# A change to a kernel

A Trainium2 kernel in raw Bass. Each change is traced through the code before it is run; then its result is given, and at the end why.

## The inputs

From the reference program:

~~~python
D_MODEL = 1024
BATCH = 1
SEQ = 1024
DEPTH = 1
DEC_BATCH = 1
DEC_SEQ = 64
PAST_LEN = 512
CHUNK = 64
D_MIX = D_MODEL
POOL_WINDOWS = (2, 4, 8, 16)
POOL_GROUPS = len(POOL_WINDOWS)
POOL_WIDTH = D_MIX // 2
POOL_GROUP_DIM = POOL_WIDTH // POOL_GROUPS
POOL_HIST = max(POOL_WINDOWS) - 1
SB_WIDTH = D_MIX - POOL_WIDTH
SB_HEAD_DIM = 64
SB_HEADS = SB_WIDTH // SB_HEAD_DIM
QBLOCK = 128
N_GROUPS = 4
EXPERTS_PER_GROUP = 4
N_EXPERTS = N_GROUPS * EXPERTS_PER_GROUP
TOP_K = 2
D_EXPERT = D_MODEL // 4
ALPHA = (2 * DEPTH) ** 0.25
BETA = (8 * DEPTH) ** -0.25
LN_EPS = 1e-5
kernel_name = "hybrid_pool_stickbreak_hmoe_stream_step"
_drawn_inputs = setup_inputs
def setup_inputs(seed: int = 0) -> dict:
    key = jax.random.key(seed)
    ks = jax.random.split(key, 24)
    def nrm(k, shape, scale=1.0):
        return jax.random.normal(k, shape, jnp.float32) * scale
    d = D_MODEL
    col_scale = jnp.concatenate([
        jnp.full((POOL_WIDTH,), BETA, jnp.float32),
        jnp.ones((2 * SB_WIDTH,), jnp.float32),
        jnp.full((SB_WIDTH,), BETA, jnp.float32)])
    return {
        'x_prompt': nrm(ks[0], (BATCH, SEQ, d)),
        'x_sample': nrm(ks[1], (DEC_BATCH, DEC_SEQ, d)),
        'c_prompt': nrm(ks[2], (BATCH, d)),
        'c_sample': nrm(ks[3], (DEC_BATCH, d)),
        'cache_k': nrm(ks[4], (DEPTH, DEC_BATCH, PAST_LEN, SB_HEADS, SB_HEAD_DIM)),
        'cache_v': nrm(ks[5], (DEPTH, DEC_BATCH, PAST_LEN, SB_HEADS, SB_HEAD_DIM), BETA),
        'state_pool': nrm(ks[6], (DEPTH, DEC_BATCH, POOL_HIST, POOL_WIDTH), BETA),
        'w_mod': nrm(ks[7], (DEPTH, d, 6 * d), 0.1 * d ** -0.5),
        'b_mod': nrm(ks[8], (DEPTH, 6 * d), 0.02),
        'w_in': nrm(ks[9], (DEPTH, d, POOL_WIDTH + 3 * SB_WIDTH), d ** -0.5) * col_scale,
        'w_pool': nrm(ks[10], (DEPTH, POOL_GROUPS, POOL_GROUP_DIM, POOL_GROUP_DIM), POOL_GROUP_DIM ** -0.5),
        'pool_scale': 1.0 + nrm(ks[11], (DEPTH, POOL_WIDTH), 0.1),
        'w_out': nrm(ks[12], (DEPTH, D_MIX, d), BETA * D_MIX ** -0.5),
        'ln1_g': 1.0 + nrm(ks[13], (DEPTH, d), 0.05),
        'ln1_b': nrm(ks[14], (DEPTH, d), 0.02),
        'ln2_g': 1.0 + nrm(ks[15], (DEPTH, d), 0.05),
        'ln2_b': nrm(ks[16], (DEPTH, d), 0.02),
        'w_group': nrm(ks[17], (DEPTH, d, N_GROUPS), d ** -0.5),
        'b_group': nrm(ks[18], (DEPTH, N_GROUPS), 0.01),
        'w_router': nrm(ks[19], (DEPTH, d, N_EXPERTS), d ** -0.5),
        'b_router': nrm(ks[20], (DEPTH, N_EXPERTS), 0.01),
        'w_up': nrm(ks[21], (DEPTH, N_EXPERTS, d, 2 * D_EXPERT), d ** -0.5),
        'w_down': nrm(ks[22], (DEPTH, N_EXPERTS, D_EXPERT, d), BETA * D_EXPERT ** -0.5),
    }
def setup_inputs(seed=0):
    import zlib
    import numpy as np
    out = dict(_drawn_inputs(seed))
    spreads = {}
    factors = {'cache_k': 5.884,
     'cache_v': 2.904,
     'state_pool': 3.453,
     'ln2_b': 2.859,
     'b_group': 6.268,
     'b_router': 26.479}
    for name, (base, spread) in spreads.items():
        noise = np.random.default_rng([zlib.crc32(name.encode()), seed]).standard_normal(out[name].shape)
        drawn = base * np.exp(spread * noise) if base else spread * noise
        out[name] = __import__('jax').numpy.asarray(drawn.astype(out[name].dtype))
    for name, factor in factors.items():
        out[name] = (out[name] * factor).astype(out[name].dtype)
    return out
~~~

## The kernel

This version passes the check below. Parts that the changes do not touch are left out, as marked.

~~~python
from contextlib import ExitStack, contextmanager
import concourse.bass as bass
from concourse import mybir
ALU = mybir.AluOpType
ACT = mybir.ActivationFunctionType
AX_X = mybir.AxisListType.X
F32 = mybir.dt.float32
F32R = mybir.dt.float32r
BF16 = mybir.dt.bfloat16
I32 = mybir.dt.int32
P = 128
D = 1024
KC = D // P
SEQ, DEC = 1024, 64
NT = SEQ + DEC
PT = SEQ // P
TILES = PT + 1
# ... lines 18 to 23 left out
HIST = 15
EPS = 1e-5
ALPHA = 2.0 ** 0.25
FC = 16
CH = [(0, 364), (364, 364), (728, 360)]
GROUPS = [(0, 4), (4, 8), (8, 9)]
NG, EPG, NE = 4, 4, 16
# ... lines 31 to 38 left out
def one_room(nc, ctx, shape, *tensors):
    out = []
    for n, (name, dt) in enumerate(tensors):
        guard = nc.sbuf_tensor(name, shape, dt)
        if n < len(tensors) - 1:
            out.append(guard.__enter__())
            guard.__exit__(None, None, None)
        else:
            out.append(ctx.enter_context(guard))
    return out
# ... lines 49 to 59 left out
def turns(eng, count, per):
    before = {t: t.n for t in per}
# ... lines 62 to 65 left out
    for t, by in per.items():
        assert t.n - before[t] == by, (t.sem, t.n - before[t], by)
        t.turns = 0
        t.n = before[t] + by * count
def build(nc, x_prompt, x_sample, c_prompt, c_sample, cache_k, cache_v, state_pool,
# ... lines 71 to 79 left out
    with ExitStack() as outer:
        def osb(name, shape, dt=F32):
            return outer.enter_context(nc.sbuf_tensor(name, shape, dt))
        ident = osb("ident", [P, P])
        psum = outer.enter_context(nc.psum_tensor("psum", [P, 8, 512], F32))
# ... lines 85 to 87 left out
        gates = osb("gates", [P, TILES, 2])
        with ExitStack() as mid:
            proj = mid.enter_context(nc.sbuf_tensor("proj", [P, FC, NT], F32))
# ... lines 91 to 99 left out
def block_a(nc, ident, mhalf, psum, proj, utail, mod_d, x_prompt, x_sample, c_prompt, c_sample,
            w_mod, b_mod, w_in, state_pool):
    with ExitStack() as ctx:
        def sb(name, shape, dt=F32):
            return ctx.enter_context(nc.sbuf_tensor(name, shape, dt))
        def sem(name):
            return ctx.enter_context(nc.semaphore(name))
# ... lines 107 to 135 left out
        w_loaded = [sem("w_loaded0"), sem("w_loaded1")]
# ... lines 137 to 148 left out
        def _(sp):
# ... lines 150 to 155 left out
            sp.dma_start(stage[0:DEC, 0, :], x_sample[0]).then_inc(x_loaded[2], 16)
            def load_w(m, slot):
                src = w_in[0, :, bass.ds(m * P, P)].rearrange("(k p) c -> p k c", p=P)
                sp.dma_start(w_raw[:, slot, :, :], src).then_inc(w_loaded[slot], 16)
# ... lines 160 to 177 left out
        def _(pool):
            step = Tally(pool_step)
            def then(ins):
                step.inc(ins)
                pool.wait_ge(pool_step, step.n)
# ... lines 183 to 231 left out
            for sec in range(1, SECS):
                pool.wait_ge(mod_copied, sec + 1)
                pool.tensor_tensor(modrow[:, sec, :], modrow[:, sec, :], modb[:, sec, :], ALU.add).then_inc(mod_ready, 1)
# ... lines 235 to 237 left out
        def _(pe):
# ... lines 239 to 243 left out
            for g in range(4):
                last = pe.transpose(psum[:, 6, 16 + 16 * g:16 + 16 * g + HIST], hist[:, g * P:(g + 1) * P], ident[0:HIST, 0:HIST])
            last.then_inc(cT_done, 1)
# ... lines 247 to 293 left out
        def _(act):
            act.sem_inc(proj_copied, 2)
            act.sem_inc(mod_copied, 1)
            for t in range(TILES):
# ... lines 298 to 300 left out
                act.activation(xT[:, :, t * P:t * P + r], src, ACT.Copy).then_inc(xT_copied, 1)
            for k in range(KC):
                act.wait_ge(hn_ready, k + 1)
                act.activation(hn_hi[:, k, :], xT[:, k, :], ACT.Copy).then_inc(hi_ready, 1)
            with act.Fori(0, 2) as h:
                for mm in range(8):
                    slot = mm % 2
                    act.wait_ge(proj_done, h * 8 + mm + 1)
                    for c, (t0, n) in enumerate(CH):
                        cp = act.activation(proj[:, bass.ds(h * 8 + mm, 1), t0:t0 + n].rearrange("p a n -> p (a n)"),
                                            psum[:, 3 * slot + c, 0:n], ACT.Copy)
                    cp.then_inc(proj_copied, 1)
                act.wait_ge(wm_used, h * 8 + 2 * KC)
                act.activation(modrow[:, bass.ds(h + 1, 1), :].rearrange("p a n -> p (a n)"), psum[:, 7, :], ACT.Copy).then_inc(mod_copied, 1)
        @block.vector
        def _(dve):
            step = Tally(a_dve)
            def then(ins):
                step.inc(ins)
                dve.wait_ge(a_dve, step.now)
            dve.wait_ge(cT_done, 1)
            dve.wait_ge(const_ready, 3)
            for b in range(2):
                cp = dve.tensor_copy(cT[:, :, b], psum[:, 6, b * KC:(b + 1) * KC])
            cp.then_inc(cT_ready, 1)
            dve.tensor_copy(ext[:, :, 0:HIST], psum[:, 6, 16:80].rearrange("p (g c) -> p g c", c=16)[:, :, 0:HIST]).then_inc(hist_ready, 1)
            def split(m, slot, loaded, free):
                dve.wait_ge(w_loaded[slot], loaded)
# ... lines 329 to 332 left out
                dve.tensor_tensor(w_lo[:, slot, :, :], w_raw[:, slot, :, :], w_hi[:, slot, :, :].bitcast(F32),
                                  ALU.subtract).then_inc(w_split, 1)
            for g, (lo, hi) in enumerate(GROUPS):
# ... lines 336 to 344 left out
                dve.tensor_scalar(vpe[:, lo:hi], mv[:, lo:hi, 1], EPS, None, ALU.add).then_inc(vpe_ready, 1)
                dve.wait_ge(rstd_ready, g + 1)
                for t, r, x in tiles:
                    dve.tensor_scalar(x[0:r, :], x[0:r, :], mv[0:r, t, 0:1], rstd[0:r, t:t + 1], ALU.subtract, ALU.mult).then_inc(xn_ready, 1)
            dve.wait_ge(modb_loaded, 32)
            for lo, hi, sec in ((64, P, 0), (0, 64, 1), (0, P, 2)):
                dve.tensor_scalar(modb[lo:hi, sec, :], modb[lo:hi, sec, :], 1.0, None, ALU.add).then_inc(modb_one, 1)
            dve.wait_ge(modb_one, 3)
            dve.wait_ge(wm_used, KC)
            dve.tensor_tensor(modrow[:, 0, :], psum[:, 7, :], modb[:, 0, :], ALU.add).then_inc(mod_sum0, 1)
# ... lines 355 to 359 left out
            def low(k):
                dve.wait_ge(hi_ready, k + 1)
                dve.tensor_tensor(hn_lo[:, k, :], xT[:, k, :], hn_hi[:, k, :].bitcast(F32), ALU.subtract).then_inc(lo_ready, 1)
# ... lines 363 to 390 left out
def block_b(nc, ident, mhalf, psum, proj, utail, logits, mod_d, x1_d, hn2_d, x_prompt, x_sample,
# ... lines 392 to 394 left out
    nu = len(units)
    with ExitStack() as ctx:
        def sb(name, shape, dt=F32):
            return ctx.enter_context(nc.sbuf_tensor(name, shape, dt))
        def sem(name):
            return ctx.enter_context(nc.semaphore(name))
# ... lines 401 to 411 left out
        wp = sb("wp", [P, 4, P])
        psc = sb("psc", [P, 4])
# ... lines 414 to 426 left out
        g1s, sc2s, sh2s = [vn_room[:, n * D:(n + 1) * D] for n in range(3)]
# ... lines 428 to 430 left out
        hn2T = left[:, :, :].rearrange("p a b -> p (a b)")[:, 0:D].rearrange("p (k c) -> p k c", c=P)
# ... lines 432 to 435 left out
        w_loaded, wo_loaded, rows_in, kc_loaded = map(sem, ("bw_loaded", "wo_loaded", "rows_in", "kc_loaded"))
# ... lines 437 to 441 left out
        tail_turned, tail_copied = map(sem, ("tail_turned", "tail_copied"))
        old_turned, old_copied = map(sem, ("old_turned", "old_copied"))
        pool_mixed, pool_copied = map(sem, ("pool_mixed", "pool_copied"))
# ... lines 445 to 448 left out
        var_ready, rstd_ready = map(sem, ("var_ready", "b_rstd_ready"))
        n1_ready, x1_mid, x1_ready, n2_ready, hn2_mid, hn2_ready = map(sem, ("n1_ready", "x1_mid", "x1_ready", "n2_ready", "hn2_mid", "hn2_ready"))
        x1_stored = [sem("x1_stored0"), sem("x1_stored1")]
# ... lines 452 to 458 stand in the diff
        def mod_row(dst, b, part):
            return dst, mod_d[b, part * D:(part + 1) * D].partition_broadcast(P)
        @block.sync
        def _(sp):
            sp.dma_start(kc, cache_k[0, 0].rearrange("(s p) h d -> p s (h d)", p=P)).then_inc(kc_loaded, 16)
            sp.dma_start(wp[:, :, :], w_pool[0].rearrange("g c d -> c g d")).then_inc(w_loaded, 16)
            sp.dma_start(psc[:, :], pool_scale[0].rearrange("(g p) -> p g", p=P), allow_slow_non_contiguous=True).then_inc(w_loaded, 16)
            sp.dma_start(v_old[:, :, :], cache_v[0, 0].rearrange("(s p) h d -> p s (h d)", p=P)).then_inc(w_loaded, 16)
            sp.dma_start(wgr[:, :, 0:NG], w_group[0].rearrange("(k p) n -> p k n", p=P)).then_inc(w_loaded, 16)
            sp.dma_start(wgr[:, :, NG:NLOG], w_router[0].rearrange("(k p) n -> p k n", p=P)).then_inc(w_loaded, 16)
            sp.dma_start(blog[:, 0:NG], b_group[0].partition_broadcast(P)).then_inc(w_loaded, 16)
            sp.dma_start(blog[:, NG:NLOG], b_router[0].partition_broadcast(P)).then_inc(w_loaded, 16)
# ... lines 471 to 477 left out
            sp.wait_ge(tail_copied, 2)
            sp.dma_start(pool_prompt[0, 0], tail_st[:, 0, :]).then_inc(out_stored, 16)
            sp.dma_start(pool_sample[0, 0], tail_st[:, 1, :]).then_inc(out_stored, 16)
            sp.dma_start(wo_raw[:, :, :], w_out[0].rearrange("(k p) n -> p k n", p=P)).then_inc(wo_loaded, 16)
# ... lines 482 to 492 left out
            sp.wait_ge(pv_done, nu)
# ... lines 494 to 511 left out
        def _(pool):
# ... lines 513 to 523 left out
            pool.dma_start(spare, zeros[:, None, :].broadcast_to(list(spare.shape))).then_inc(spare_zeroed, 16)
            for j in range(TILES):
# ... lines 526 to 529 left out
                pool.tensor_tensor(res[0:r, s, :], res[0:r, s, :], l1g[0:r, :], ALU.mult).then_inc(x1_mid, 1)
                pool.wait_ge(x1_mid, j + 1)
                pool.tensor_tensor(res[0:r, s, :], res[0:r, s, :], l1b[0:r, :], ALU.add).then_inc(x1_ready, 1)
# ... lines 533 to 537 left out
                scale, shift = (sc2, sh2) if j < PT else (sc2s, sh2s)
                pool.tensor_tensor(hn2[0:r, s, :], hn2[0:r, s, :], scale[0:r, :], ALU.mult).then_inc(hn2_mid, 1)
                pool.wait_ge(hn2_mid, j + 1)
                pool.tensor_tensor(hn2[0:r, s, :], hn2[0:r, s, :], shift[0:r, :], ALU.add).then_inc(hn2_ready, 1)
            pool.wait_ge(spare_zeroed, 16)
        @block.tensor
        def _(pe):
            for t in range(TILES):
# ... lines 546 to 549 left out
                for f in range(4):
                    pe.transpose(psum[0:r, 2 * s, f * P:(f + 1) * P], proj[:, 8 + f, t * P:t * P + r], ident[:, :])
                for f in range(4):
                    mm = pe.transpose(psum[0:r, 2 * s + 1, f * P:(f + 1) * P], proj[:, 12 + f, t * P:t * P + r], ident[:, :])
# ... lines 554 to 559 left out
            pe.wait_ge(k_copied, TILES)
            pe.wait_ge(v_copied, TILES)
            for p in range(PAIRS):
                for s in range(4):
# ... lines 564 to 578 stand in the diff
                r, s = rows(i), u % 2
                if u >= 2:
                    pe.wait_ge(take_ready, u - 1)
                for h in range(2):
                    qT = proj[64 * h:64 * h + 64, 4 + p, i * P:i * P + r]
                    k = k_old[64 * h:64 * h + 64, p, :] if old else proj[64 * h:64 * h + 64, 8 + p, s0:s0 + n]
                    mm = pe.matmul(psum[0:r, 2 * s + h, 0:n], qT, k, start=True, stop=not top)
                if top:
                    for h in range(2):
                        lo = 64 * h if r == DEC else 0
# ... lines 589 to 591 left out
            def turn(u):
                i, p, at, n, *_ = units[u]
# ... lines 594 to 617 left out
            def mix(j):
# ... lines 619 to 623 left out
                if j == 0:
                    pe.wait_ge(take_ready, nu)
# ... lines 626 to 643 left out
                    pe.wait_ge(logits_copied, j)
                for k in range(KC):
                    mm = pe.matmul(psum[0:r, 7, 0:NLOG], hn2T[:, k, 0:r], wgr[:, k, :], start=(k == 0), stop=(k == KC - 1))
                mm.then_inc(logits_done, 1)
# ... lines 648 to 653 stand in the diff
                    values(u - 2)
            for j in range(TILES + 2):
                if j < TILES:
                    mix(j)
# ... lines 658 to 661 left out
        def _(act):
            for t in range(TILES):
                r, s = rows(t), t % 2
                act.wait_ge(kv_turned, t + 1)
# ... lines 666 to 681 stand in the diff
            def sticks(u):
                i, p, at, n, *_ = units[u]
                r, s = rows(i), u % 2
                act.wait_ge(z_done, u + 1)
                if u >= 2:
                    act.wait_ge(a_ready, u - 1)
                act.activation(stay[0:r, s, :, 0:n], psum[0:r, 2 * s:2 * s + 2, 0:n], ACT.Sigmoid, scale=-0.125).then_inc(stay_ready, 1)
# ... lines 689 to 694 stand in the diff
                m = min(P, n)
                for h in range(2):
                    act.wait_ge(a_turned, 2 * u + h + 1)
# ... lines 698 to 700 left out
                    act.activation(aT[0:m, s, h, 0:nb, 0:r], src, ACT.Copy).then_inc(aT_copied, 1)
            def mix_high(j):
# ... lines 703 to 705 left out
                if j == 1:
                    act.wait_ge(a_turned, 2 * nu)
                act.activation(mixin[s][:, 0, :, 0:r], proj[:, 0:KC, j * P:j * P + r], ACT.Copy).then_inc(mix_hi_ready, 1)
            def copy_h(j):
# ... lines 710 to 713 left out
                for half in range(2):
                    src = psum[:, 4 + half, :].rearrange("p (k c) -> p k c", c=P)[:, :, 0:r]
                    cp = act.activation(hn2T[:, 4 * half:4 * half + 4, 0:r], src, ACT.Copy)
                cp.then_inc(h_copied, 1)
            for u in range(nu + 1):
                if u < nu:
# ... lines 720 to 725 stand in the diff
            for j in range(TILES):
                if j + 2 < TILES:
                    mix_high(j + 2)
                copy_h(j)
        @block.vector
        def _(dve):
            step = Tally(b_dve)
            def then(ins):
                step.inc(ins)
                dve.wait_ge(b_dve, step.n)
# ... lines 736 to 740 left out
            def weights(u):
                i, p, at, n, old, s0, top, *_ = units[u]
# ... lines 743 to 746 left out
                for h in range(2):
                    first = 1.0 if top else left[0:r, h, at + n:at + n + 1]
                    w = stay[0:r, s, h, 0:n][:, ::-1]
                    ins = dve.tensor_tensor_scan(left[0:r, h, at:at + n][:, ::-1], w, w, first, ALU.mult, ALU.bypass)
# ... lines 751 to 753 left out
                dve.tensor_tensor(take[0:r, s, :, 0:n], take[0:r, s, :, 0:n], left[0:r, :, at + 1:at + 1 + n], ALU.mult).then_inc(a_ready, 1)
            def copy_att(u):
                i, p = units[u][0:2]
                r = rows(i)
# ... lines 758 to 763 stand in the diff
                dve.tensor_tensor(wo_lo[:, k, :], raw, wo_hi[:, k, :].bitcast(F32), ALU.subtract).then_inc(wo_split, 1)
            def mix_low(j):
                r, s = rows(j), j % 2
                dve.wait_ge(mix_hi_ready, j + 1)
                dve.tensor_tensor(mixin[s][:, 1, :, 0:r], proj[:, 0:KC, j * P:j * P + r], mixin[s][:, 0, :, 0:r].bitcast(F32),
                                  ALU.subtract).then_inc(mix_lo_ready, 1)
            def copy_mix(j):
# ... lines 771 to 777 left out
                dve.tensor_tensor(res[0:r, s, :], psum[0:r, 2 * s:2 * s + 2, :].rearrange("p b n -> p (b n)"), gate[0:r, :],
                                  ALU.mult).then_inc(mix_copied, 1)
            def moments(src, r, j, which):
# ... lines 781 to 784 left out
                dve.tensor_scalar(ve[0:r, which:which + 1], mv1[0:r, 1:2], EPS, None, ALU.add).then_inc(var_ready, 1)
            def residual(j):
# ... lines 787 to 789 left out
                dve.scalar_tensor_tensor(out=res[0:r, s, :], in0=xb[0:r, :], scalar=ALPHA, in1=res[0:r, s, :],
                                         op0=ALU.mult, op1=ALU.add).then_inc(res_ready, 1)
                dve.wait_ge(res_ready, j + 1)
                moments(res[0:r, s, :], r, j, 0)
            def norm1(j):
                r, s = rows(j), j % 2
                dve.wait_ge(rstd_ready, 2 * j + 1)
                dve.tensor_scalar(res[0:r, s, :], res[0:r, s, :], mv1[0:r, 0:1], rs[0:r, 0:1], ALU.subtract, ALU.mult).then_inc(n1_ready, 1)
            def norm2(j):
# ... lines 799 to 803 left out
                dve.tensor_scalar(hn2[0:r, s, :], res[0:r, s, :], mv1[0:r, 0:1], rs[0:r, 1:2], ALU.subtract, ALU.mult).then_inc(n2_ready, 1)
            def copy_logits(j):
                r = rows(j)
# ... lines 807 to 813 stand in the diff
                if u >= 2 and units[u - 2][7]:
                    copy_att(u - 2)
                if u % 2 == 0 and 8 <= u < 8 + 2 * KC:
# ... lines 817 to 833 left out
def block_c(nc, ident, psum, logits, hn2_d, y_d, slots, gates, w_up, w_down):
    with ExitStack() as ctx:
        def sb(name, shape, dt=F32):
            return ctx.enter_context(nc.sbuf_tensor(name, shape, dt))
# ... lines 838 to 850 stand in the diff
        au = sb("au", [P, 2 * DE])
        sg = sb("sg", [P, DE])
        actv = sb("actv", [P, DE])
# ... lines 854 to 856 left out
        yst = outs[:, 0:2, :]
# ... lines 858 to 863 left out
        sel = sb("sel", [P, TILES, NE])
# ... lines 865 to 869 left out
        e12 = [sb("e1", [P, TILES, NE]), sb("e2", [P, TILES, NE])]
        both = sb("both", [P, TILES, NE])
        rank = sb("rank", [P, TILES, NE])
        before = sb("before", [P, TILES + 1, NE])
        cnt = sb("cnt", [P, TILES, NE])
        tri = sb("tri", [P, P])
        ones = sb("ones", [P, P])
        needf = sb("needf", [P, NE])
        needi = sb("needi", [P, NE], I32)
        cum = sb("cum", [P, NE])
        base = sb("base", [P, NE])
        sv = sb("sv", [P, TILES, NE])
        slotf = sb("slotf", [P, TILES, 2])
        posi = sb("posi", [P, TILES, 2], I32)
        posf = sb("posf", [P, TILES, 2])
        stf = sb("stf", [P, TILES, 2])
# ... lines 886 to 898 stand in the diff
        ntile = sb("ntile", [P, 1], I32)
        ntf = sb("ntf", [P, 1])
        ids = sb("ids", [P, TC], I32)
        idst = sb("idst", [P, 2], I32)
        r_const, r_dve, r_exp, r_shift, r_both, r_counts = map(sem, ("r_const", "r_dve", "r_exp", "r_shift", "r_both", "r_counts"))
        oneh_ready, tables_ready, ids_ready = map(sem, ("oneh_ready", "tables_ready", "ids_ready"))
        oneh_used = sem("oneh_used")
        up_loaded = [sem(f"up_loaded{s}") for s in range(NW)]
        down_loaded = [sem(f"down_loaded{s}") for s in range(NW)]
# ... lines 908 to 916 left out
        def wide(ap, n):
            return ap.broadcast_to(list(ap.shape[:-1]) + [n])
        block = ctx.enter_context(nc.Block())
        @block.sync
        def _(sp):
            def load(e, s, last):
                up = w_up[0, bass.ds(e, 1)].rearrange("a (k p) n -> p (a k) n", p=P)
                dn = w_down[0, bass.ds(e, 1)].rearrange("a (k p) n -> p (a k) n", p=P)
                at = s * WE
                if last is not None:
                    sp.wait_ge(up_done, last + 1)
                sp.dma_start(we_raw[:, at:at + UP].rearrange("p (k n) -> p k n", k=KC), up).then_inc(up_loaded[s], 16)
                if last is not None:
                    sp.wait_ge(down_done, last + 1)
                sp.dma_start(we_raw[:, at + UP:at + WE].rearrange("p (k n) -> p k n", k=2), dn).then_inc(down_loaded[s], 16)
# ... lines 932 to 943 left out
        def _(dve):
            step = Tally(r_dve)
            def then(ins):
                step.inc(ins)
                dve.wait_ge(r_dve, step.n)
# ... lines 949 to 957 left out
            dve.tensor_tensor(gsh[:, :, :], G, wide(gmax[:, :, :], NG), ALU.subtract).then_inc(r_shift, 1)
# ... lines 959 to 968 left out
            for c in range(2):
                dve.tensor_tensor(e12[c][:, :, :].rearrange("p t (g e) -> p t g e", g=NG),
                                  goh[:, :, :, None].broadcast_to([P, TILES, NG, EPG]),
                                  oh[c][:, :, None, :].broadcast_to([P, TILES, NG, EPG]), ALU.mult).then_inc(r_dve, 1)
# ... lines 973 to 977 left out
            dve.tensor_tensor(both[:, :, :], e12[0][:, :, :], e12[1][:, :, :], ALU.add).then_inc(r_both, 1)
            dve.wait_ge(r_exp, 2)
            then(dve.tensor_reduce(pg[:, :, :].rearrange("p t a -> p (t a)"), gex[:, :, :], AX_X, ALU.add))
            then(dve.tensor_scalar(l1[:, :, :], l2[:, :, :], 1.0, None, ALU.add))
            then(dve.tensor_tensor(l1[:, :, :], l1[:, :, :], pg[:, :, :], ALU.mult))
            then(dve.reciprocal(gates[:, :, 0:1], l1[:, :, :]))
            then(dve.tensor_tensor(gates[:, :, 1:2], gates[:, :, 0:1], l2[:, :, :], ALU.mult))
            dve.wait_ge(r_counts, 1)
            dve.tensor_copy(rank[:, :, :], psum[:, 6, 0:TILES * NE].rearrange("p (t e) -> p t e", e=NE))
            then(dve.tensor_copy(cnt[:, :, :], psum[:, 7, 0:TILES * NE].rearrange("p (t e) -> p t e", e=NE)))
            for t in range(TILES):
                then(dve.tensor_tensor(before[:, t + 1, :], before[:, t, :], cnt[:, t, :], ALU.add))
            then(dve.tensor_scalar(needi[:, :], before[:, TILES, :], float(P - 1), None, ALU.add))
            then(dve.tensor_scalar(needi[:, :], needi[:, :], 7, None, ALU.logical_shift_right))
            then(dve.tensor_copy(needf[:, :], needi[:, :]))
            then(dve.tensor_tensor_scan(cum[:, :], needf[:, :], needf[:, :], 0.0, ALU.add, ALU.bypass))
            then(dve.tensor_tensor(base[:, :], cum[:, :], needf[:, :], ALU.subtract))
            then(dve.tensor_scalar(base[:, :], base[:, :], float(P), None, ALU.mult))
            then(dve.tensor_tensor(sv[:, :, :], rank[:, :, :], before[:, 0:TILES, :], ALU.add))
            then(dve.tensor_tensor(sv[:, :, :], sv[:, :, :], base[:, None, :].broadcast_to([P, TILES, NE]), ALU.add))
            for c in range(2):
                then(dve.tensor_tensor(sel[:, :, :], sv[:, :, :], e12[c][:, :, :], ALU.mult))
                then(dve.tensor_reduce(slotf[:, :, c], sel[:, :, :], AX_X, ALU.add))
            then(dve.tensor_copy(slots[:, :, :], slotf[:, :, :]))
            then(dve.tensor_scalar(posi[:, :, :], slots[:, :, :], P - 1, None, ALU.bitwise_and))
            then(dve.tensor_copy(posf[:, :, :], posi[:, :, :]))
            then(dve.tensor_scalar(posi[:, :, :], slots[:, :, :], 7, None, ALU.logical_shift_right))
# ... lines 1005 to 1030 stand in the diff
                    dve.wait_ge(loaded[s], turn * 16 + 16)
                    a, b = s * WE + lo, s * WE + hi
                    raw = we_raw[:, a:b]
                    dve.tensor_copy(we_hi[:, a:b], raw).then_inc(wh_ready, 1)
                    dve.wait_ge(wh_ready, e * 2 + (n + 1))
                    dve.tensor_tensor(we_lo[:, a:b], raw, we_hi[:, a:b].bitcast(F32), ALU.subtract).then_inc(ready, 1)
            with dve.Fori(0, NE // NW) as i:
                for s in range(NW):
                    split(i * NW + s, s, i)
            for e in range(NE // NW * NW, NE):
                split(e, e % NW, e // NW)
        @block.gpsimd
        def _(pool):
            pool.iota(tiota[:, :], [[1, TC]], base=0, channel_multiplier=0, allow_small_or_imprecise_dtypes=True).then_inc(r_const, 1)
            pool.iota(ciota[:, :], [[1, P]], base=0, channel_multiplier=0, allow_small_or_imprecise_dtypes=True).then_inc(r_const, 1)
            pool.iota(tokid[:, :], [[P, TILES]], base=0, channel_multiplier=1, allow_small_or_imprecise_dtypes=True).then_inc(r_const, 1)
            pool.iota(prio[:, :], [[-1, 4]], base=4, channel_multiplier=0, allow_small_or_imprecise_dtypes=True).then_inc(r_const, 1)
            pool.memset(before[:, 0, :], 0.0).then_inc(r_const, 1)
# ... lines 1049 to 1052 left out
            pool.wait_ge(ids_ready, 1)
            def name_tokens(t, s, turned):
                if turned is not None:
                    pool.wait_ge(x_turned, turned)
                pool.tensor_copy(idst[:, s:s + 1], ids[:, bass.ds(t, 1)]).then_inc(idst_ready, 1)
            def gather(s):
                pool.indirect_dma_start(xg[:, s, :], None, hn2_d, bass.IndirectOffsetOnAxis(idst[:, s:s + 1], 0)).then_inc(gathered[s], 16)
            def low_x(t, s, up):
# ... lines 1061 to 1063 left out
                pool.tensor_tensor(x_lo[:, s, :, :], xf, x_hi[:, s, :, :].bitcast(F32), ALU.subtract).then_inc(x_ready, 1)
            def low_act(t, used, gathers=True):
# ... lines 1066 to 1070 left out
                pool.tensor_tensor(at_lo[:, :, :], atf[:, :, :], at_hi[:, :, :].bitcast(F32), ALU.subtract).then_inc(at_ready, 1)
            def gate_act(t, turned):
                pool.wait_ge(au_copied, t + 1)
                pool.tensor_tensor(sg[:, :], au[:, 0:DE], sg[:, :], ALU.mult).then_inc(act_mid, 1)
# ... lines 1075 to 1077 left out
                pool.tensor_tensor(actv[:, :], sg[:, :], au[:, DE:2 * DE], ALU.mult).then_inc(act_ready, 1)
# ... lines 1079 to 1106 left out
        def _(act):
# ... lines 1108 to 1112 left out
            def copy_x(t, s, up, low):
# ... lines 1114 to 1120 left out
                act.activation(xf, src, ACT.Copy).then_inc(x_copied, 1)
            def copy_act(t, used, low):
# ... lines 1123 to 1128 left out
                act.activation(atf[:, :, :], src, ACT.Copy).then_inc(at_copied, 1)
            def swish(t, free):
# ... lines 1131 to 1134 left out
                act.activation(au[:, :], psum[:, 2, :], ACT.Copy).then_inc(au_copied, 1)
            def copy_y(t, s, stored):
# ... lines 1137 to 1140 left out
                act.activation(yst[:, s, :], psum[:, 4:6, :].rearrange("p b n -> p (b n)"), ACT.Copy,
                               scale=gate).then_inc(y_copied, 1)
            def store_y(t, s):
                act.wait_ge(y_copied, t + 1)
                act.dma_start(y_d[bass.ds(t * P, P), :], yst[:, s, :]).then_inc(y_stored[s], 16)
            act.wait_ge(ids_ready, 2)
# ... lines 1147 to 1170 left out
        def _(pe):
# ... lines 1172 to 1174 left out
            pe.wait_ge(r_const, 7)
            pe.matmul(psum[:, 6, 0:TILES * NE], tri[:, :], both[:, :, :].rearrange("p t e -> p (t e)"), start=True, stop=True)
            pe.matmul(psum[:, 7, 0:TILES * NE], ones[:, :], both[:, :, :].rearrange("p t e -> p (t e)"), start=True, stop=True).then_inc(r_counts, 1)
            for t in range(TILES):
# ... lines 1179 to 1185 stand in the diff
            def turn_x(t, s, count, copied):
                pe.wait_ge(gathered[s], count)
                if copied is not None:
                    pe.wait_ge(x_copied, copied)
                for k in range(KC):
                    mm = pe.transpose(psum[:, k // 4, (k % 4) * P:(k % 4 + 1) * P], xg[:, s, k * P:(k + 1) * P], ident[:, :])
                mm.then_inc(x_turned, 1)
            def turn_act(t, copied):
                pe.wait_ge(act_ready, t + 1)
                if copied is not None:
                    pe.wait_ge(at_copied, copied)
                for k in range(2):
# ... lines 1198 to 1206 stand in the diff
                pe.wait_ge(up_ready, e + 1)
                if copied is not None:
                    pe.wait_ge(au_copied, copied)
                for k in range(KC):
                    for x, w in ((x_hi, we_hi), (x_hi, we_lo), (x_lo, we_hi)):
                        mm = pe.matmul(psum[:, 2, :], x[:, s, k, :], w[:, bass.ds(at + k * 2 * DE, 2 * DE)],
                                       start=(k == 0 and x is x_hi and w is we_hi), stop=(k == KC - 1 and x is x_lo))
                mm.then_inc(up_done, 1)
            def down(t, place, copied):
# ... lines 1216 to 1220 left out
                for k in range(2):
                    for x, w in ((at_hi, we_hi), (at_hi, we_lo), (at_lo, we_hi)):
                        for half in range(2):
                            mm = pe.matmul(psum[:, 4 + half, :], x[:, k, :], w[:, bass.ds(at + (UP + k * D + half * 512), 512)],
# ... lines 1225 to 1228 left out
            first, second = places(1)
# ... lines 1230 to 1232 left out
            up(1, 1, second, 1)
            down(0, first, None)
            more = pe.value_load(ntile[0:1, 0:1], min_val=SLOT_TILES_MIN // 2, max_val=SLOT_TILES // 2 - 1)
# ... lines 1236 to 1244 stand in the diff
            down(more * 2 + 1, places(more * 2 + 2)[0], more * 2 + 1)
def block_d(nc, mhalf, mod_d, x1_d, y_d, slots, gates, ln2_g, ln2_b, y_prompt, y_sample):
    with ExitStack() as ctx:
        def sb(name, shape, dt=F32):
            return ctx.enter_context(nc.sbuf_tensor(name, shape, dt))
        def sem(name):
            return ctx.enter_context(nc.semaphore(name))
        NB = 4
        y = sb("y", [P, NB, D])
        x1 = sb("x1", [P, NB, D])
        g2 = sb("g2", [P, 2, D])
        l2g, l2b = sb("l2g", [P, D]), sb("l2b", [P, D])
# ... lines 1257 to 1267 left out
        block = ctx.enter_context(nc.Block())
        @block.sync
        def _(sp):
# ... lines 1271 to 1276 left out
            sp.dma_start(g2[:, 0, :], mod_d[0, 5 * D:6 * D].partition_broadcast(P)).then_inc(gate_row[0], 16)
# ... lines 1278 to 1283 left out
            sp.dma_start(g2[:, 1, :], mod_d[1, 5 * D:6 * D].partition_broadcast(P)).then_inc(gate_row[1], 16)
# ... lines 1285 to 1295 left out
        def _(pool):
            def first(j):
# ... lines 1298 to 1300 left out
                pool.indirect_dma_start(y[0:r, s, :], None, y_d,
                                        bass.IndirectOffsetOnAxis(slots[0:r, j, 0:1], 0)).then_inc(y_in[s], 16)
            def second(j):
                r, s = rows(j), j % NB
                pool.wait_ge(y_in[s], 32 * (j // NB) + 16)
                pool.indirect_dma_start(y[0:r, s, :], None, y_d, bass.IndirectOffsetOnAxis(slots[0:r, j, 1:2], 0),
                                        compute_op=ALU.add).then_inc(y_in[s], 16)
# ... lines 1308 to 1311 left out
            for j in range(TILES + 1):
# ... lines 1313 to 1320 left out
                if j >= 1:
# ... lines 1322 to 1325 left out
                    pool.tensor_tensor(x1[0:r, s, :], x1[0:r, s, :], l2b[0:r, :], ALU.add).then_inc(finished, 1)
        @block.scalar
        def _(act):
            for j in range(TILES):
                r, s = rows(j), j % NB
                act.wait_ge(d_shift, j + 1)
                act.activation(x1[0:r, s, :], x1[0:r, s, :], ACT.Identity, bias=shift[0:r, j:j + 1],
                               scale=rs[0:r, j:j + 1]).then_inc(normed, 1)
        @block.vector
        def _(dve):
            step = Tally(d_dve)
            def then(ins):
                step.inc(ins)
                dve.wait_ge(d_dve, step.n)
            def scale(j):
# ... lines 1341 to 1344 left out
                dve.tensor_tensor(y[0:r, s, :], y[0:r, s, :], g2[0:r, j // PT, :], ALU.mult).then_inc(scaled, 1)
            def residual(j):
# ... lines 1347 to 1349 left out
                dve.scalar_tensor_tensor(out=x1[0:r, s, :], in0=x1[0:r, s, :], scalar=ALPHA, in1=y[0:r, s, :],
                                         op0=ALU.mult, op1=ALU.add).then_inc(d_sum, 1)
# ... lines 1352 to 1356 left out
                dve.tensor_scalar(ve[0:r, j:j + 1], mv[0:r, j, 1:2], EPS, None, ALU.add).then_inc(d_var, 1)
            def turn_mean(j):
                r = rows(j)
                dve.wait_ge(d_rstd, j + 1)
                dve.scalar_tensor_tensor(out=shift[0:r, j:j + 1], in0=mv[0:r, j, 0:1], scalar=-1.0, in1=rs[0:r, j:j + 1],
                                         op0=ALU.mult, op1=ALU.mult).then_inc(d_shift, 1)
            def gain(j):
                r, s = rows(j), j % NB
                dve.wait_ge(normed, j + 1)
                dve.tensor_tensor(x1[0:r, s, :], x1[0:r, s, :], l2g[0:r, :], ALU.mult).then_inc(gained, 1)
# ... lines 1367 to 1397 left out
~~~

## The check

Each version is built for the chip and then run in the instruction-level simulator with its race detector on. The run must end, and the outputs must be finite and agree with the reference within bounds. A version can fail by a data race, a semaphore race, a deadlock, NaN or inf, wrong values, a read of memory that it has not written, or a refusal by the build. The simulator fills memory that was never written with NaN and refuses most reads of bytes that still belong to an earlier tile.

## Change 1, to the kernel above

~~~diff
--- before.py
+++ after.py
@@ -452,7 +452,8 @@
         hn2_stored = [sem("hn2_stored0"), sem("hn2_stored1")]
         h_turned, h_copied, logits_done, logits_copied = map(sem, ("h_turned", "h_copied", "logits_done", "logits_copied"))
         sample_rows = sem("sample_rows")
-        last_unit = nu - 1
+        POOL_PIECES = ((0, 512), (512, 512), (SEQ, DEC))
+        POOL_FROM = 2
         sample_units = sum(u[0] == PT for u in units)
         zeros_ready, spare_zeroed = map(sem, ("zeros_ready", "spare_zeroed"))
         block = ctx.enter_context(nc.Block())
@@ -564,15 +565,12 @@
                     mm = pe.transpose(psum[:, p, s * P:(s + 1) * P], kc[:, s, p * P:(p + 1) * P], ident[:, :])
             mm.then_inc(old_turned, 1)
             pe.wait_ge(w_loaded, 16 * 7)
-            pe.wait_ge(tail_copied, 2)
-            for g in range(4):
-                if g:
-                    pe.wait_ge(pool_copied, g)
-                for c, (t0, n) in enumerate(((0, 512), (512, 512), (SEQ, DEC))):
-                    mm = pe.matmul(psum[:, 4 + c, 0:n], wp[:, g, :], proj[:, g, t0:t0 + n], start=True, stop=True)
-                mm.then_inc(pool_mixed, 1)
+            def pool_map(n):
+                g, (t0, w) = n // 3, POOL_PIECES[n % 3]
+                if n:
+                    pe.wait_ge(pool_copied, n)
+                pe.matmul(psum[:, 7, 0:w], wp[:, g, :], proj[:, g, t0:t0 + w], start=True, stop=True).then_inc(pool_mixed, 1)
             pe.wait_ge(old_copied, 1)
-            pe.wait_ge(pool_copied, 4)
             pe.wait_ge(b_const, 4)
             def scores(u):
                 i, p, at, n, old, s0, top, *_ = units[u]
@@ -648,6 +646,8 @@
             for u in range(nu + 2):
                 if u < nu:
                     scores(u)
+                if 0 <= u - POOL_FROM < 12:
+                    pool_map(u - POOL_FROM)
                 if 1 <= u <= nu:
                     turn(u - 1)
                 if u >= 2:
@@ -666,16 +666,12 @@
                 if t >= 2:
                     act.wait_ge(k_stored[s], 16 * (t // 2))
                 act.activation(k_st[0:r, s, :], psum[0:r, 2 * s, :], ACT.Copy).then_inc(k_copied, 1)
+            act.wait_ge(w_loaded, 16 * 7)
             act.wait_ge(tail_turned, 1)
             for b in range(2):
                 act.activation(tail_st[:, b, :], psum[0:HIST, 4 + b, :], ACT.Copy).then_inc(tail_copied, 1)
             act.wait_ge(old_turned, 1)
             act.activation(k_old, psum[:, 0:4, :], ACT.Copy).then_inc(old_copied, 1)
-            for g in range(4):
-                act.wait_ge(pool_mixed, g + 1)
-                for c, (t0, n) in enumerate(((0, 512), (512, 512), (SEQ, DEC))):
-                    cp = act.activation(proj[:, g, t0:t0 + n], psum[:, 4 + c, 0:n], ACT.Copy, scale=psc[:, g:g + 1])
-                cp.then_inc(pool_copied, 1)
             act.wait_ge(k_stored[0], 16 * 5)
             act.wait_ge(k_stored[1], 16 * 4)
             act.wait_ge(out_stored, 16 * (TILES + 2))
@@ -689,6 +685,10 @@
                 if u >= 2:
                     act.wait_ge(a_turned, 2 * (u - 1))
                 act.activation(take[0:r, s, :, 0:n], psum[0:r, 2 * s:2 * s + 2, 0:n], ACT.Sigmoid, scale=0.125).then_inc(take_ready, 1)
+            def copy_pool(n):
+                g, (t0, w) = n // 3, POOL_PIECES[n % 3]
+                act.wait_ge(pool_mixed, n + 1)
+                act.activation(proj[:, g, t0:t0 + w], psum[:, 7, 0:w], ACT.Copy, scale=psc[:, g:g + 1]).then_inc(pool_copied, 1)
             def copy_aT(u):
                 i, p, at, n, *_ = units[u]
                 r, s, nb = rows(i), u % 2, -(-n // P)
@@ -720,6 +720,8 @@
                     sticks(u)
                 if u >= 1:
                     copy_aT(u - 1)
+                if 0 <= u - POOL_FROM < 12:
+                    copy_pool(u - POOL_FROM)
             act.wait_ge(att_copied, TILES * PAIRS)
             mix_high(0)
             mix_high(1)
@@ -758,6 +760,8 @@
                 dve.wait_ge(pv_done, u + 1)
                 dve.tensor_copy(proj[:, 4 + p, i * P:i * P + r], psum[:, 6, 0:r]).then_inc(att_copied, 1)
             def split_wo(k):
+                if k == 0:
+                    dve.wait_ge(wo_loaded, 16)
                 raw = wo_raw[:, k, :]
                 dve.tensor_copy(wo_hi[:, k, :], raw).then_inc(wo_hi_ready, 1)
                 dve.wait_ge(wo_hi_ready, k + 1)
@@ -807,7 +811,6 @@
                 dve.wait_ge(logits_done, j + 1)
                 dve.tensor_tensor(logits[0:r, j, :], psum[0:r, 7, 0:NLOG], blog[0:r, :], ALU.add).then_inc(logits_copied, 1)
             dve.wait_ge(w_loaded, 16 * 7)
-            dve.wait_ge(wo_loaded, 16)
             for u in range(nu + 2):
                 if u < nu:
                     weights(u)
@@ -838,13 +841,14 @@
         def sem(name):
             return ctx.enter_context(nc.semaphore(name))
         NW = 3
+        MADE_SO = "the routing tables are made on chip within these bounds"
         TC = SLOT_TILES + 2
         UP, DN = KC * 2 * DE, 2 * D
         WE = UP + DN
         we_hi = sb("we_hi", [P, NW * WE], F32R)
         we_raw, we_lo = one_room(nc, ctx, [P, NW * WE], ("we_raw", F32), ("we_lo", F32R))
         xg = sb("xg", [P, 2, D])
-        outs = sb("outs", [P, 3, D])
+        outs, onehot = one_room(nc, ctx, [P, 3, D], ("outs", F32), ("onehot", F32R))
         xf = outs[:, 2, :].rearrange("p (k c) -> p k c", c=P)
         x_hi = sb("x_hi", [P, 2, KC, P], F32R)
         x_lo = sb("x_lo", [P, 2, KC, P], F32R)
@@ -886,13 +890,18 @@
         tiota = sb("tiota", [P, TC])
         ciota = sb("ciota", [P, P])
         tokid = sb("tokid", [P, TILES])
-        onp = outs[:, :, :].rearrange("p a b -> p (a b)")[:, 0:TILES * 2 * P].rearrange("p (t c n) -> p t c n", c=2, n=P)
-        ont = sb("ont", [P, TILES, 2, 2, TC])
+        onp = onehot[:, :, :].rearrange("p a b -> p (a b)")[:, 0:TILES * 2 * P].rearrange("p (t c n) -> p t c n", c=2, n=P)
+        ont = sb("ont", [P, TILES, 2, 3, TC], F32R)
+        xg_room = xg[:, :, :].rearrange("p a b -> p (a b)")
+        cmp = xg_room[:, 0:TC * NE].rearrange("p (t e) -> p t e", e=NE)
+        onf = xg_room[:, TC * NE:TC * NE + TILES * 2 * TC].rearrange("p (t c n) -> p t c n", c=2, n=TC)
+        g_hi = sb("g_hi", [P, TILES, 2], F32R)
+        g_lo = sb("g_lo", [P, TILES, 2])
         gslot = sb("gslot", [P, TC])
-        cmp = sb("cmp", [P, TC, NE])
         texpf = sb("texpf", [P, TC])
-        tab = sb("tab", [P, TC, 2], I32)
-        texp, toff = tab[:, :, 0], tab[:, :, 1]
+        tab = sb("tab", [P, TC], I32)
+        texp = sb("texp", [P, TC], I32)
+        tpack = sb("tpack", [P, TC + 1])
         tq = sb("tq", [P, TC], I32)
         tqf = sb("tqf", [P, TC])
         cumi = sb("cumi", [P, NE], I32)
@@ -1005,26 +1014,32 @@
             then(dve.tensor_copy(stf[:, :, :], posi[:, :, :]))
             full = [P, TILES, 2]
             dve.tensor_tensor(onp, ciota[:, None, None, :].broadcast_to(full + [P]), posf[:, :, :, None].broadcast_to(full + [P]), ALU.is_equal)
-            then(dve.tensor_tensor(ont[:, :, :, 0, :], tiota[:, None, None, :].broadcast_to(full + [TC]),
+            dve.tensor_copy(g_hi[:, :, :], gates[:, :, :])
+            then(dve.tensor_tensor(onf, tiota[:, None, None, :].broadcast_to(full + [TC]),
                                    stf[:, :, :, None].broadcast_to(full + [TC]), ALU.is_equal))
-            then(dve.tensor_tensor(ont[:, :, :, 1, :], ont[:, :, :, 0, :], gates[:, :, :, None].broadcast_to(full + [TC]), ALU.mult))
-            dve.tensor_tensor(ont[:, :, :, 0, :], ont[:, :, :, 0, :], tokid[:, :, None, None].broadcast_to(full + [TC]), ALU.mult).then_inc(oneh_ready, 1)
-            then(dve.tensor_tensor(cmp[:, :, :], cum[:, None, :].broadcast_to([P, TC, NE]),
+            then(dve.tensor_tensor(g_lo[:, :, :], gates[:, :, :], g_hi[:, :, :].bitcast(F32), ALU.subtract))
+            for n, v in enumerate((tokid[:, :, None, None], g_hi[:, :, :, None].bitcast(F32), g_lo[:, :, :, None])):
+                last = dve.tensor_tensor(ont[:, :, :, n, :], onf, v.broadcast_to(full + [TC]), ALU.mult)
+            last.then_inc(oneh_ready, 1)
+            then(dve.tensor_tensor(cmp, cum[:, None, :].broadcast_to([P, TC, NE]),
                                    tiota[:, :, None].broadcast_to([P, TC, NE]), ALU.is_le))
-            then(dve.tensor_reduce(texpf[:, :], cmp[:, :, :], AX_X, ALU.add))
-            then(dve.tensor_scalar(texp, texpf[:, :], float(NE - 1), None, ALU.min))
+            then(dve.tensor_reduce(texpf[:, :], cmp, AX_X, ALU.add))
+            then(dve.tensor_scalar(texp[:, :], texpf[:, :], float(NE - 1), None, ALU.min))
             then(dve.tensor_copy(cumi[:, :], cum[:, :]))
-            then(dve.tensor_scalar(tq[:, :], texp, 11.0, None, ALU.mult))
+            then(dve.tensor_scalar(tq[:, :], texp[:, :], 11.0, None, ALU.mult))
             then(dve.tensor_scalar(tq[:, :], tq[:, :], 5, None, ALU.logical_shift_right))
             then(dve.tensor_copy(tqf[:, :], tq[:, :]))
-            then(dve.scalar_tensor_tensor(out=tqf[:, :], in0=tqf[:, :], scalar=-float(NW), in1=texp, op0=ALU.mult, op1=ALU.add))
-            then(dve.tensor_scalar(toff, tqf[:, :], float(WE), None, ALU.mult))
+            then(dve.scalar_tensor_tensor(out=tqf[:, :], in0=tqf[:, :], scalar=-float(NW), in1=texp[:, :], op0=ALU.mult, op1=ALU.add))
+            then(dve.memset(tpack[:, 0:1], 0.0))
+            then(dve.scalar_tensor_tensor(out=tpack[:, 1:TC + 1], in0=tqf[:, :], scalar=16.0, in1=texp[:, :], op0=ALU.mult, op1=ALU.add))
+            then(dve.scalar_tensor_tensor(out=tab[:, :], in0=tpack[:, 1:TC + 1], scalar=64.0, in1=tpack[:, 0:TC], op0=ALU.mult, op1=ALU.add))
             then(dve.tensor_scalar(ntile[:, :], cum[:, NE - 1:NE], 1.0, None, ALU.add))
             then(dve.tensor_scalar(ntile[:, :], ntile[:, :], 1, None, ALU.logical_shift_right))
             dve.tensor_scalar(ntile[:, :], ntile[:, :], 1, None, ALU.subtract).then_inc(tables_ready, 1)
             dve.wait_ge(oneh_used, 1)
             dve.tensor_copy(ids[:, :], psum[:, 6, 0:TC]).then_inc(ids_ready, 1)
-            dve.tensor_copy(gslot[:, :], psum[:, 6, TC:2 * TC]).then_inc(ids_ready, 1)
+            then(dve.tensor_copy(gslot[:, :], psum[:, 6, TC:2 * TC]))
+            dve.tensor_tensor(gslot[:, :], psum[:, 6, 2 * TC:3 * TC], gslot[:, :], ALU.add).then_inc(ids_ready, 1)
             dve.wait_ge(tables_ready, 1)
             def split(e, s, turn):
                 for n, (lo, hi, loaded, ready) in enumerate(((0, UP, up_loaded, up_ready), (UP, WE, down_loaded, down_ready))):
@@ -1179,7 +1194,7 @@
                 r = rows(t)
                 pe.wait_ge(oneh_ready, 1)
                 for c in range(2):
-                    mm = pe.matmul(psum[:, 6, 0:2 * TC], onp[0:r, t, c, :], ont[0:r, t, c, :, :].rearrange("p n t -> p (n t)"), start=(t == 0 and c == 0),
+                    mm = pe.matmul(psum[:, 6, 0:3 * TC], onp[0:r, t, c, :], ont[0:r, t, c, :, :].rearrange("p n t -> p (n t)"), start=(t == 0 and c == 0),
                                    stop=(t == PT and c == 1))
             mm.then_inc(oneh_used, 1)
             pe.wait_ge(tables_ready, 1)
@@ -1198,9 +1213,9 @@
                     mm = pe.transpose(psum[:, 3, k * P:(k + 1) * P], actv[:, k * P:(k + 1) * P], ident[:, :])
                 mm.then_inc(act_turned, 1)
             def places(t):
-                row = tab[0:1, bass.ds(t - 1, 2), :].rearrange("p a b -> p (a b)")
-                _, v = nc.values_load_multi_w_load_instructions(row, engines=[mybir.EngineType.PE], min_val=0, max_val=(NW - 1) * WE)
-                return v[0:2], v[2:4]
+                both = pe.value_load(tab[0:1, bass.ds(t, 1)], min_val=0, max_val=4095)
+                return [(v & 15, nc.s_assert_within(pe.snap(((v >> 4) & 3) * WE), 0, (NW - 1) * WE,
+                                                    skip_runtime_bounds_check_because=MADE_SO)) for v in (both & 63, both >> 6)]
             def up(t, s, place, copied):
                 e, at = place
                 pe.wait_ge(x_ready, t + 1)
@@ -1236,9 +1251,9 @@
             with pe.Fori(1, more + 1) as i:
                 for s in range(2):
                     t = i * 2 + s
-                    before, this = places(t)
                     turn_x(t + 1, 1 - s, i * 16 + 16 * (s + 1), t + 1)
                     turn_act(t - 1, t - 1)
+                    before, this = places(t)
                     up(t, s, this, t)
                     down(t - 1, before, t - 1)
             turn_act(more * 2 + 1, more * 2 + 1)
~~~

### Trace

1. Hunks in order.
 - Block B names: `last_unit` goes, `POOL_PIECES` and `POOL_FROM = 2` come.
 - PE: the pool matmuls move from banks 4, 5, 6 to bank 7 as `pool_map(n)`. The waits on `tail_copied` and on `pool_copied` 4 go. The calls fall at u = 2..13.
 - ACT: a wait on `w_loaded` is added, the old pool loop goes, and `copy_pool(n)` falls at u = 2..13.
 - DVE: the `wo_loaded` wait moves into `split_wo(0)`.
 - Block C room: `onehot` (F32R) shares with `outs`. `ont` is F32R with 3 planes. `cmp` and `onf` are views of `xg`. `g_hi`, `g_lo`, `texp`, `tpack` are new and `tab` is packed.
 - DVE table code, the 3*TC matmul, `places`, and the position of `places` in the loop change.

2. Pool counts. PE at u=2 issues `pool_map(0)` with no wait and raises `pool_mixed` to 1. ACT at u=2 runs `sticks(2)`, `copy_aT(1)`, then waits `pool_mixed` 1 and raises `pool_copied` to 1. PE at u=3 waits `pool_copied` 1. At u=7, n=5 waits 5 and ACT waits 6. At u=13, n=11 waits 11 and ACT waits 12. Twelve pieces are 4 groups times 3, and nine tiles by four pairs give well over 14 units.

3. Can these waits form a cycle? PE at u=3 needs ACT to finish iteration 2, which needs `turn(1)`. That is issued in PE iteration 2. `sticks(3)` needs only `scores(3)`, issued before `pool_map(1)`. `copy_aT(u-1)` needs `turn(u-1)`, which follows `pool_map(u-2)`, and that needs ACT only up to iteration u-1. Each edge goes backwards, so there is no cycle.

4. Bank 7. Printed loop accesses are banks 0..3 for scores and bank 6 for `copy_att`. `logits` uses 7 only in the mix loop. The bank lines of `turn` and `values` are left out. Two heads of at most 512 columns fill one bank each, and `copy_att` reads 6. Nothing printed puts anyone else in 7. Reuse between pieces is held by `pool_copied` n. The first logits matmul comes after `take_ready` nu, raised by ACT after its u=13 copy on a strict FIFO.

5. The dropped `tail_copied` wait: may a later PE write to banks 4 and 5 overtake ACT's tail reads? PE keeps `pe.wait_ge(old_copied, 1)`, and ACT raises that with `k_old`, after both tail copies. The Trainium skill (PSUM Partial Sum Buffer) calls ScalarE's queue strict FIFO. The removed `pool_copied` 4 guarded banks 4..6 from pool reads that no longer occur there.

6. In-place `proj[:, g, piece]`: ACT overwrites exactly the piece whose matmul raised `pool_mixed`. Other pieces read other columns or groups. `mix_high` reads them after `att_copied`, whose chain runs through later ACT `aT_copied`. `mix_low` waits `mix_hi_ready`. `psc` arrives before ACT reads it by `act.wait_ge(w_loaded, 16 * 7)`, and SP issues seven such DMAs first, so the full 112 is reached.

7. `wo_loaded`: its only printed DVE reader is `split_wo`, first at u=8 with k=0, where the wait now stands. DVE writes `left` after `stay_ready`, which ACT raises after its `k_stored` and `out_stored` waits. Any use of `last_unit` in left-out lines cannot be seen.

8. Block C rooms. The worst tile count is floor((2176 + 16*127)/128) = 32, so TC is taken as 34. `cmp` takes 544 words, `onf` 612, ending at 1156 of 2048 in `xg`. They do not overlap. Could a gather overwrite them early? Gather waits `ids_ready` 1, raised by DVE after `oneh_used`, hence after `oneh_ready` (the last `onf` read) and after the `cmp` reduce under `then`. That closes the reuse.

9. `onehot`: 2304 of 3072 words are written and read under that name. `outs` is written first by ACT after `ids_ready` 2, hence after PE's `oneh_used`. The writer under each name precedes the reader.

10. DVE order: the `g_hi` copy has no increment, but the following `then(... onf ...)` waits on a later instruction of the same FIFO. `g_lo` reads `g_hi` after it and is itself waited. The three `ont` writes read `onf`, `g_hi`, `g_lo`, all complete. `last` raises `oneh_ready` once, behind `onp` and the other planes. PE waits 1.

11. Values. Does F32R lose token ids? The largest is 1087, needing 11 significant bits, times 1.0. The Trainium skill does not say F32R's width; the kernel's hi/lo scheme with the low-by-low product dropped presumes about that many bits or more. Gates travel as hi plus lo and are summed: `gslot` is copied from columns TC..2TC under `then`, then plane 2TC..3TC is added with only one PSUM input. The matmul writes 102 columns of bank 6, after `rank` was copied.

12. Packed table: `tpack[t+1]` = 16*slot + expert, at most 2*16+15 = 47. `tab[t]` = 64*place(t) + place(t-1), at most 3055, under 4095. The quotient e*11>>5 is e//3: e=2 gives 0, e=8 gives 2, e=11 gives 3, e=15 gives 5. For t=1 the low half is place(0) and the high half place(1), the old order. The last call `places(more*2+2)[0]` gives place(2*more+1), as needed, at index at most 32 of 34. `tpack[:, 0]` is set by the memset, so nothing unwritten is read.

13. PE registers: `both & 63` and `both >> 6` feed `v & 15` for `wait_ge` and a snapped `((v >> 4) & 3) * WE`, bounded to 2*WE = 12288. The load is repeated in every pass, so no stale value is carried. `places` moves behind `turn_x` and `turn_act`, neither of which takes a place. `tab` is complete because `tables_ready` was waited. Readers of the old `toff` in left-out lines cannot be checked.

14. Space: `ont` +2448 bytes, `cmp` -2176, `tpack` +140, `g_hi` and `g_lo` +144, `tab` with `texp` 0: net +556 bytes per partition. The two weight rooms take 147456 and `xg`, `outs`, `x_hi`, `x_lo` 36864, so the block is full, but left-out allocations prevent an exact total. This stays a small build risk.

15. Weighing: no printed fault is certain. The riskiest new access is `onf` and `cmp` in `xg` before the gathers, closed by `oneh_used` followed by `ids_ready`. Next come bank 7 in the unit loop and the builder's treatment of the register expressions. The forecast is that the version passes.

Verdict before the run: it passes the check (chance of passing: 80 in 100).

### Result

The version passed the check.

## Why change 1 passed

A near version was refused by the build:

~~~text
AssertionError: ran out of SBUF while allocating tensor cmp (dt.float32[128, 34, 16]); need 2176B, have 1144B (base=228200, top=229344)
  line 1404, in kernel: build(nc, *args)
  line 98, in build: block_c(nc, ident, psum, logits, hn2_d, y_d, slots, gates, w_up, w_down)
  line 895, in block_c: cmp = sb("cmp", [P, TC, NE])
  line 837, in sb: return ctx.enter_context(nc.sbuf_tensor(name, shape, dt))
~~~

From that version to this one (the hunks that bear on the fault; 12 others are left out):

~~~diff
--- before.py
+++ after.py
@@ -889,9 +893,10 @@
         onp = onehot[:, :, :].rearrange("p a b -> p (a b)")[:, 0:TILES * 2 * P].rearrange("p (t c n) -> p t c n", c=2, n=P)
         ont = sb("ont", [P, TILES, 2, 3, TC], F32R)
-        onf = sb("onf", [P, TILES, 2, TC])
+        xg_room = xg[:, :, :].rearrange("p a b -> p (a b)")
+        cmp = xg_room[:, 0:TC * NE].rearrange("p (t e) -> p t e", e=NE)
+        onf = xg_room[:, TC * NE:TC * NE + TILES * 2 * TC].rearrange("p (t c n) -> p t c n", c=2, n=TC)
         g_hi = sb("g_hi", [P, TILES, 2], F32R)
         g_lo = sb("g_lo", [P, TILES, 2])
         gslot = sb("gslot", [P, TC])
-        cmp = sb("cmp", [P, TC, NE])
         texpf = sb("texpf", [P, TC])
         tab = sb("tab", [P, TC], I32)
@@ -1011,13 +1016,13 @@
             dve.tensor_tensor(onp, ciota[:, None, None, :].broadcast_to(full + [P]), posf[:, :, :, None].broadcast_to(full + [P]), ALU.is_equal)
             dve.tensor_copy(g_hi[:, :, :], gates[:, :, :])
-            then(dve.tensor_tensor(onf[:, :, :, :], tiota[:, None, None, :].broadcast_to(full + [TC]),
+            then(dve.tensor_tensor(onf, tiota[:, None, None, :].broadcast_to(full + [TC]),
                                    stf[:, :, :, None].broadcast_to(full + [TC]), ALU.is_equal))
             then(dve.tensor_tensor(g_lo[:, :, :], gates[:, :, :], g_hi[:, :, :].bitcast(F32), ALU.subtract))
             for n, v in enumerate((tokid[:, :, None, None], g_hi[:, :, :, None].bitcast(F32), g_lo[:, :, :, None])):
-                last = dve.tensor_tensor(ont[:, :, :, n, :], onf[:, :, :, :], v.broadcast_to(full + [TC]), ALU.mult)
+                last = dve.tensor_tensor(ont[:, :, :, n, :], onf, v.broadcast_to(full + [TC]), ALU.mult)
             last.then_inc(oneh_ready, 1)
-            then(dve.tensor_tensor(cmp[:, :, :], cum[:, None, :].broadcast_to([P, TC, NE]),
+            then(dve.tensor_tensor(cmp, cum[:, None, :].broadcast_to([P, TC, NE]),
                                    tiota[:, :, None].broadcast_to([P, TC, NE]), ALU.is_le))
-            then(dve.tensor_reduce(texpf[:, :], cmp[:, :, :], AX_X, ALU.add))
+            then(dve.tensor_reduce(texpf[:, :], cmp, AX_X, ALU.add))
             then(dve.tensor_scalar(texp[:, :], texpf[:, :], float(NE - 1), None, ALU.min))
             then(dve.tensor_copy(cumi[:, :], cum[:, :]))
~~~

The change most easily breaks on SBUF space. `ont` grows from two planes to three, 7344 bytes per partition, and a one-plane work array `onf` of 2448 bytes is needed beside `cmp` of 2176.

The near version gave both their own tensors. Its build stopped at `cmp = sb("cmp", [P, TC, NE])`: "need 2176B, have 1144B", 1032 bytes short. The rule comes from the message.

Here `cmp` and `onf` are views of `xg_room`, at words 0 to 544 and 544 to 1156 of 2048. By raw sizes this frees 4624 bytes and leaves about 3592 at that point. The tensors printed after it need about 1036 before padding.

The borrowed bytes are safe because of `pool.wait_ge(ids_ready, 1)` before the gathers into `xg`. DVE raises `ids_ready` only after its wait on `oneh_used`. PE raises that after waiting on `oneh_ready`, whose increment sits on the last read of `onf`. The `cmp` reduce stands under `then` before that point.

The near run stopped at allocation, so its other differences, whose hunks are left out, are not run.

On a chip. No chip run of this version is shown, and a pass in the simulator leaves that open.

The trace in hindsight. Step 3 is false where it says that `sticks(3)` needs only `scores(3)`: it also waits `a_ready` 2 from DVE and `a_turned` 4. The second is raised by `turn(1)`, issued in PE iteration 2, and the run ended without a deadlock. Step 8 decided the reuse: 544 + 612 = 1156 words of 2048, with the gathers held by `ids_ready`; the message confirms its 34 by `[128, 34, 16]`. Step 14's sum recounts: 2448 - 2176 + 140 + 144 = 556, and 147456 + 36864 = 184320. Its total rested on left-out allocations, and it did not count what separate `onf` and `cmp` would cost, which is the near failure. Step 4 rested on the left-out banks of `turn` and `values`, and step 7 on the left-out call of `split_wo`. The pass settles in the simulator the doubts about bank 7, F32R values, the space and the builder's view of the register expressions.

To carry over. When a change widens an SBUF table and places its scratch in a buffer that is filled later, add up the view ranges against that buffer. Then follow the semaphore chain from the last scratch read to the first real write, here the gather.
